# A change to a kernel

A Trainium2 kernel in Tile. Each change is traced through the code before it is run; then its result is given, and at the end why.

## The inputs

From the reference program:

~~~python
D_MODEL = 1024
BATCH = 1
SEQ = 1024
DEPTH = 2
HEAD_DIM = 64
FOX_HEADS = 8
FOX_WIDTH = FOX_HEADS * HEAD_DIM
POOL_GROUPS = 4
POOL_WINDOWS = (2, 4, 8, 16)
POOL_WIDTH = D_MODEL - FOX_WIDTH
POOL_GROUP_DIM = POOL_WIDTH // POOL_GROUPS
Q_BLOCK = 128
IN_COLS = 4 * FOX_WIDTH + FOX_HEADS + POOL_WIDTH
SPLITS = (FOX_WIDTH, 2 * FOX_WIDTH, 3 * FOX_WIDTH, 4 * FOX_WIDTH, 4 * FOX_WIDTH + FOX_HEADS)
RWKV_HEADS = D_MODEL // HEAD_DIM
DECAY_LORA = 64
AAA_LORA = 64
MV_LORA = 32
GATE_LORA = 160
D_FF = -(-(8 * D_MODEL) // (3 * 256)) * 256
RMS_EPS = 1e-6
GN_EPS = 64e-5
N_EVEN = (DEPTH + 1) // 2
N_ODD = DEPTH // 2
kernel_name = 'fox_pool_rwkv7_hybrid_trunk'
_drawn_inputs = setup_inputs
def setup_inputs(seed: int = 0) -> dict:
    key = jax.random.key(seed)
    keys = jax.random.split(key, 40)
    counter = [0]
    f32 = jnp.float32
    def nk():
        counter[0] += 1
        return keys[counter[0] - 1]
    def nrm(shape, scale):
        return jax.random.normal(nk(), shape, f32) * scale
    def gain(shape):
        return 1.0 + 0.1 * jax.random.normal(nk(), shape, f32)
    D, F, ne, no = D_MODEL, D_FF, N_EVEN, N_ODD
    return {
        'x': nrm((BATCH, SEQ, D), 1.0),
        'mix_norm': gain((DEPTH, D)),
        'ffn_norm': gain((DEPTH, D)),
        'ffn_w_gate': nrm((DEPTH, D, F), D ** -0.5),
        'ffn_w_up': nrm((DEPTH, D, F), D ** -0.5),
        'ffn_w_down': nrm((DEPTH, F, D), F ** -0.5),
        'hy_w_in': nrm((ne, D, IN_COLS), D ** -0.5),
        'hy_f_bias': 2.0 + 0.5 * jax.random.normal(nk(), (ne, FOX_HEADS), f32),
        'hy_q_gain': gain((ne, HEAD_DIM)),
        'hy_k_gain': gain((ne, HEAD_DIM)),
        'hy_pool_w': nrm((ne, POOL_GROUPS, POOL_GROUP_DIM, POOL_GROUP_DIM), POOL_GROUP_DIM ** -0.5),
        'hy_pool_scale': gain((ne, POOL_WIDTH)),
        'hy_w_out': nrm((ne, D, D), D ** -0.5),
        'rw_mu': jax.random.uniform(nk(), (no, 6, D), f32),
        'rw_w_r': nrm((no, D, D), D ** -0.5),
        'rw_w_k': nrm((no, D, D), D ** -0.5),
        'rw_w_v': nrm((no, D, D), D ** -0.5),
        'rw_w0': nrm((no, D), 0.5),
        'rw_w1': nrm((no, D, DECAY_LORA), D ** -0.5),
        'rw_w2': nrm((no, DECAY_LORA, D), 0.5 * DECAY_LORA ** -0.5),
        'rw_a0': nrm((no, D), 0.5),
        'rw_a1': nrm((no, D, AAA_LORA), D ** -0.5),
        'rw_a2': nrm((no, AAA_LORA, D), 0.5 * AAA_LORA ** -0.5),
        'rw_g1': nrm((no, D, GATE_LORA), D ** -0.5),
        'rw_g2': nrm((no, GATE_LORA, D), GATE_LORA ** -0.5),
        'rw_k_k': gain((no, D)),
        'rw_k_a': gain((no, D)),
        'rw_r_k': nrm((no, RWKV_HEADS, HEAD_DIM), 0.1),
        'rw_ln_w': gain((no, D)),
        'rw_ln_b': nrm((no, D), 0.02),
        'rw_w_o': nrm((no, D, D), D ** -0.5),
        'rw_v0': nrm((max(no - 1, 0), D), 0.5),
        'rw_v1': nrm((max(no - 1, 0), D, MV_LORA), D ** -0.5),
        'rw_v2': nrm((max(no - 1, 0), MV_LORA, D), 0.5 * MV_LORA ** -0.5),
    }
def setup_inputs(seed=0):
    import zlib
    import numpy as np
    out = dict(_drawn_inputs(seed))
    spreads = {}
    factors = {'hy_q_gain': 3.94, 'hy_k_gain': 3.408, 'rw_k_k': 6.645, 'rw_ln_b': 7.658}
    for name, (base, spread) in spreads.items():
        noise = np.random.default_rng([zlib.crc32(name.encode()), seed]).standard_normal(out[name].shape)
        drawn = base * np.exp(spread * noise) if base else spread * noise
        out[name] = __import__('jax').numpy.asarray(drawn.astype(out[name].dtype))
    for name, factor in factors.items():
        out[name] = (out[name] * factor).astype(out[name].dtype)
    return out
~~~

## The kernel

This version passes the check below. Parts that the changes do not touch are left out, as marked.

~~~python
from contextlib import ExitStack
import numpy as np
import concourse.bass as bass
import concourse.tile as tile
from concourse import mybir
from concourse._compat import with_exitstack
F32 = mybir.dt.float32
F32R = mybir.dt.float32r
AF = mybir.ActivationFunctionType
ALU = mybir.AluOpType
AX = mybir.AxisListType
PSUM = bass.MemoryType.PSUM
P = 128
D = 1024
KT = 8
S = 1024
HN = 512
# ... lines 18 to 39 left out
FC = {}
_c = 0
for _n, _w in (("maskT", 128), ("maskQ", 128), ("icnt", 64), ("blk8", 1024)):
    FC[_n] = _c
# ... lines 44 to 49 left out
    same = (i[:, None] // 64) == (i[None, :] // 64)
# ... lines 51 to 61 left out
class K:
    pass
# ... lines 64 to 71 left out
def rd(ap):
    return ap.bitcast(F32)
def setup(ctx, tc, k):
# ... lines 75 to 77 left out
    k.ps = ctx.enter_context(tc.tile_pool(name="ps", bufs=1, space=PSUM))
    k.uid = 0
    k.cc = k.const.tile([P, NCC], F32, tag="cc", name="cc")
    k.cv = k.const.tile([P, NCV], F32, tag="cv", name="cv")
    k.eps = k.const.tile([P, 2], F32, tag="eps", name="eps")
# ... lines 83 to 88 stand in the diff
def cst(k, n, w=None, p=P):
    w = w or P
    return k.cc[0:p, CC[n]:CC[n] + w]
def cvec(k, n, j=0, p0=0, p1=P):
    return k.cv[p0:p1, CV[n] + j:CV[n] + j + 1]
def nm(k, s):
    k.uid += 1
    return f"{s}_{k.uid}"
# ... lines 97 to 104 left out
def tt(k, e, out, a, b, op):
    (k.nc.vector if e == "V" else k.nc.gpsimd).tensor_tensor(out, a, b, op)
def pst(k, tag, bufs):
    return k.ps.tile([P, HN], F32, tag=tag, name=nm(k, tag), bufs=bufs)
def load_w(k, ap):
# ... lines 110 to 112 left out
    raw = k.wp.tile([P, 1024], F32, tag="wraw", name=nm(k, "wraw"), bufs=k.wbufs)
    hi = k.wp.tile([P, 1024], F32R, tag="whi", name=nm(k, "whi"), bufs=k.wbufs)
    lo = k.wp.tile([P, 1024], F32R, tag="wlo", name=nm(k, "wlo"), bufs=k.wbufs)
    dst = raw[0:p, 0:n]
    if len(ap.shape) == 3:
        dst = dst.rearrange("p (a b) -> p a b", b=ap.shape[2])
# ... lines 119 to 123 left out
def mark(k, label):
    i = k.nc.vector.memset(k.mk, 0.0)
    MARKS.append((int(i.ins.name.split("-")[1]), label))
def mm3(k, out, pairs):
    nc = k.nc
    n = len(pairs)
    for i, ((wh, wl), (xh, xl)) in enumerate(pairs):
# ... lines 131 to 136 stand in the diff
    hi = pool.tile([P, n], F32R, tag=tag, name=nm(k, tag + "h"), bufs=bufs)
    lo = pool.tile([P, n], F32R, tag=tag, name=nm(k, tag + "l"), bufs=bufs)
    copy_to(k, ehi, hi, src)
    tt(k, elo, lo, src, rd(hi), ALU.subtract)
# ... lines 141 to 147 left out
    def tile(self, n):
        return self.pool.tile([P, HN], F32, tag="nt", name=nm(self.k, n), bufs=self.k.ntbufs)
    def add(self, x, esq="A", eacc="V"):
# ... lines 151 to 166 left out
        rs = self.tile("rs")
        nc.scalar.activation(rs, ms, AF.Ln, bias=k.eps[:, 0:1])
        nc.scalar.activation(rs, rs, AF.Exp, scale=-0.5)
        return rs
def fox(k, ins, H, hpool, xpool):
    nc, tc = k.nc, k.tc
    ctx = ExitStack()
    ap_ = ctx.enter_context(tc.tile_pool(name="fox", bufs=1, side="right", reuse_waits="tile"))
    def tmp(n):
        return ap_.tile([P, HN + 16], F32, tag="tmp", name=nm(k, n), bufs=4)
    big = ap_.tile([P, 2, HN], F32, tag="bc", name="fc8", bufs=1).rearrange("p a b -> p (a b)")
    fc = ap_.tile([P, 320], F32, tag="fc", name="fc")
    nc.scalar.dma_start(fc, ins["fconst"][:, 0:320])
    nc.scalar.dma_start(big[0:8], ins["fconst"][0:8, FC["blk8"]:FC["blk8"] + 8 * P])
    identR = ap_.tile([P, P], F32R, tag="identR", name="identR")
    nc.scalar.copy(identR, cst(k, "ident"))
    maskTR = ap_.tile([P, P], F32R, tag="maskTR", name="maskTR")
    nc.scalar.copy(maskTR, fc[:, FC["maskT"]:FC["maskT"] + P])
    maskQR = ap_.tile([P, P], F32R, tag="maskQR", name="maskQR")
    nc.scalar.copy(maskQR, fc[:, FC["maskQ"]:FC["maskQ"] + P])
    gq = ap_.tile([P, 1], F32, tag="gq", name="gq")
# ... lines 188 to 201 stand in the diff
        nc.scalar.activation(az, zb, AF.Abs)
        nc.scalar.activation(az, az, AF.Exp, scale=-1.0)
        nc.scalar.activation(az, az, AF.Ln, bias=1.0)
# ... lines 205 to 207 left out
    ncumT = ap_.tile([P, 8, 8], F32, tag="ncumT", name="ncumT")
    pc = pst(k, "t", 1)
    for j in range(8):
        nc.tensor.transpose(pc[:, 8 * j:8 * j + 8], cum[j // 4][:, P * (j % 4):P * (j % 4) + P], cst(k, "ident")[0:8, 0:8])
    nc.vector.tensor_scalar(ncumT.rearrange("p a b -> p (a b)"), pc[:, 0:64], -1.0, None, ALU.mult)
    cumR = ap_.tile([8, S], F32R, tag="cumR", name="cumR")
    for half in range(2):
        nc.vector.tensor_copy(cumR[:, half * HN:half * HN + HN], cum[half])
    selR = ap_.tile([8, 8 * P], F32R, tag="selR", name="selR")
    nc.vector.tensor_copy(selR, big[0:8])
    KA = [ap_.tile([P, S], F32R, tag=f"KA{a}", name=f"KA{a}") for a in range(2)]
    QA = [ap_.tile([P, S], F32R, tag=f"QA{a}", name=f"QA{a}") for a in range(2)]
    KB = [ap_.tile([P, S], F32R, tag=f"KB{a}", name=f"KB{a}") for a in range(2)]
    QB = [ap_.tile([P, S], F32R, tag=f"QB{a}", name=f"QB{a}") for a in range(2)]
    VH = [ap_.tile([P, 8, P], F32R, tag=f"VH{a}", name=f"VH{a}") for a in range(2)]
    VL = [ap_.tile([P, 8, P], F32R, tag=f"VL{a}", name=f"VL{a}") for a in range(2)]
    for a in range(2):
        own = slice(64 * a, 64 * a + 64)
        oth = slice(64 - 64 * a, 128 - 64 * a)
        nc.gpsimd.memset(QB[a][oth].bitcast(F32), 0.0)
        nc.gpsimd.memset(KB[a][oth].bitcast(F32), 0.0)
        nc.gpsimd.memset(KB[a][64 - 64 * a:72 - 64 * a].bitcast(F32), 1.0)
# ... lines 230 to 247 stand in the diff
                t = ap_.tile([P, HN], F32, tag="a" + which, name=nm(k, "a" + which), bufs=2)
                nc.vector.scalar_tensor_tensor(t, o, g, rs, ALU.mult, ALU.mult)
                getattr(r, which)[half] = t
# ... lines 251 to 283 stand in the diff
                nc.tensor.transpose(pv[:, P * b:P * b + P], r.v[half][:, P * b:P * b + P], cst(k, "ident"))
            pvb = pv.rearrange("p (b c) -> p b c", c=P)
            for a in range(2):
                own = slice(64 * a, 64 * a + 64)
# ... lines 288 to 364 stand in the diff
            else:
                nc.gpsimd.tensor_copy(u[:, 0:16], prev[:, HN:HN + 16])
            nc.scalar.copy(u[:, 16:], o)
            prev = u
            cur, lo = u, 0
            pp = [tmp("pa"), tmp("pb")]
            for st in range(g + 1):
                sh = 1 << st
                dst = pp[st % 2]
                lo += sh
                nc.gpsimd.tensor_tensor(dst[:, lo:], cur[:, lo:], cur[:, lo - sh:16 + HN - sh], ALU.add)
                cur = dst
            t = ap_.tile([P, HN], F32, tag="pt", name=nm(k, "pp"), bufs=2)
            n0 = 0
            if half == 0:
                n0 = 16
                nc.gpsimd.tensor_tensor(t[:, 0:16], cur[:, 16:32], fc[:, FC["icnt"] + 16 * g:FC["icnt"] + 16 * g + 16], ALU.mult)
                nc.gpsimd.tensor_tensor(t[:, 0:16], t[:, 0:16], u[:, 16:32], ALU.subtract)
            nc.vector.scalar_tensor_tensor(t[:, n0:], cur[:, 16 + n0:], 1.0 / w, u[:, 16 + n0:], ALU.mult, ALU.subtract)
            ph = ap_.tile([P, HN], F32R, tag="ph", name=nm(k, "pph"), bufs=2)
            pl = ap_.tile([P, HN], F32R, tag="pl", name=nm(k, "ppl"), bufs=2)
# ... lines 386 to 410 stand in the diff
    nc = k.nc
    rs = norm.rstd()
    for kt in range(KT):
# ... lines 414 to 420 stand in the diff
        acts = {}
        for fb in range(fb0, fb0 + n):
            w = load_w(k, ins[f"wg{L}"][fb])
# ... lines 424 to 437 stand in the diff
        last = gi == len(groups) - 1
        if last:
            order = [(m, half) for half in halves for m in range(8)]
        else:
            order = [(m, half) for m in range(8) for half in halves]
        cur = None
        for m, half in order:
            if cur != m:
# ... lines 446 to 452 stand in the diff
        fb0 += n
EXP_M05 = 0.6065306597126334
class Rwkv:
    def __init__(self, k, ins, dram):
        self.k, self.ins, self.dram = k, ins, dram
        self.d = {}
    def dt(self, n):
        if n not in self.d:
            self.d[n] = self.dram.tile([P, HN], F32, tag=n, name=n, bufs=1)
        return self.d[n]
    def norm(self, half, rs, x, hp):
        k, nc = self.k, self.k.nc
        hs = []
        for kt in range(KT):
# ... lines 467 to 475 left out
    def mix(self, i, hs, mp, tp):
        k, nc = self.k, self.k.nc
        out = []
        for kt in range(KT):
            h = hs[kt]
            t = tp.tile([P, HN], F32, tag="ht", name=nm(k, "mt"), bufs=2)
            nc.scalar.activation(t, h[:, 0:HN], AF.Copy, scale=cvec(k, f"mu{i}", kt))
            nc.vector.scalar_tensor_tensor(t, h[:, 1:], k.om[:, 8 * i + kt:8 * i + kt + 1], t, ALU.mult, ALU.add)
            out.append(split(k, mp, "mx", self.mx_bufs, t, "A", "G"))
        return out
    def spill(self, tp, src, n, func=None, **kw):
        k, nc = self.k, self.k.nc
        t = tp.tile([P, HN], F32, tag="sg", name=nm(k, "ev"), bufs=k.sgbufs)
        nc.scalar.activation(t, src, func or AF.Copy, **kw)
        nc.scalar.dma_start(self.dt(n), t)
    def loras(self, half, hd, mp, tp):
        k, nc, ins = self.k, self.k.nc, self.ins
# ... lines 493 to 499 stand in the diff
            l = tp.tile([P, HN], F32R, tag="nt", name=nm(k, "lol"), bufs=k.ntbufs)
            nc.scalar.copy(h[0:m], t[0:m])
# ... lines 502 to 521 stand in the diff
        for i, n in ((2, "k"), (3, "v"), (0, "r")):
            mx = self.mix(i, hd, mp, tp)
# ... lines 524 to 530 stand in the diff
        self.cp = cp
        self.msk = cp.tile([P, 2, 64], F32, tag="msk", name="msk")
        nc.sync.dma_start(self.msk, self.ins["rconst"])
# ... lines 534 to 536 left out
        self.S = cp.tile([P, 8, 64], F32, tag="S", name="S")
# ... lines 538 to 547 left out
    def job(self, grp, half):
# ... lines 549 to 553 left out
        BT, KTT, VT = (big(n) for n in ("BT", "KT", "VT"))
        Pc = cp.tile([P, 8, 4], F32, tag="Pc", name=nm(k, "Pc"), bufs=2)
        ident = cst(k, "ident")
# ... lines 557 to 562 stand in the diff
            nc.vector.tensor_tensor_scan(L, self.rst, sg, 0.0, ALU.mult, ALU.add)
# ... lines 564 to 569 left out
            kr = self.load(f"k{p}_{half}")
            sq = self.t2("sq")[:, 0:HN]
# ... lines 572 to 577 stand in the diff
            nc.scalar.activation(ri, ri, AF.Exp, scale=-0.5)
            kn = self.t2("kn")[:, 0:HN]
            nc.vector.scalar_tensor_tensor(kn, kr, cvec(k, "k_k", p), ri, ALU.mult, ALU.mult)
            nc.gpsimd.tensor_tensor(c3(AL[:, i]), c3(kn), ep[:, :, 0:64], ALU.mult)
            a = self.load(f"a{p}_{half}")
            ta = self.t2("ta")[:, 0:HN]
# ... lines 584 to 593 left out
            kt = self.t2("kt")[:, 0:HN]
            nc.gpsimd.tensor_tensor(kt, kp, en, ALU.mult)
            v = self.load(f"v{p}_{half}")
            rkw = cp.tile([P, P], F32, tag="rkw", name=nm(k, "rkw"), bufs=2)
# ... lines 598 to 603 stand in the diff
            al, rt = AL[:, i], RT[:, i]
            for lhs, rhs, dst, mi in ((be, al, XT, 0), (kt, al, AK, 0), (be, rt, RB, 1), (kt, rt, RK, 1)):
                sc = pst(k, "s", 2)
                for c in range(8):
                    cs = slice(64 * c, 64 * c + 64)
# ... lines 609 to 614 stand in the diff
                    sl = slice(P * t, P * t + P)
                    if w is None:
                        nc.tensor.transpose(pt[:, sl], src[:, sl], ident)
                    else:
                        nc.tensor.matmul(pt[:, sl], src[:, sl], w, start=True, stop=True)
                p4 = pt.rearrange("p (t h d) -> p t h d", h=2, d=64)
                d4 = dst[:, i].rearrange("p (t c d) -> p t c d", c=2, d=64)
# ... lines 622 to 634 stand in the diff
            pv = pd[:, 0:n * j].rearrange("p (a b) -> p a b", b=j)
# ... lines 636 to 641 stand in the diff
        for q in range(4):
            qs = slice(32 * q, 32 * q + 32)
            d = 32 * (q % 2)
# ... lines 645 to 651 stand in the diff
                for p0 in (0, 64):
                    nc.tensor.matmul(gps[p0 + 32:p0 + 64, 32 * u:32 * u + 32], xt[p0:p0 + 32, 16 * b + u, 32:64],
                                     t11[p0:p0 + 32, 16 * b + u], start=True, stop=True, tile_position=(p0, p0 + 32))
            g = self.t2("g")[:, 0:HN]
# ... lines 656 to 661 stand in the diff
                    nc.tensor.matmul(xps[p0:p0 + 32, 32 * u:32 * u + 32], g[p0 + 32:p0 + 64, 32 * u:32 * u + 32],
                                     xt[p0 + 32:p0 + 64, 16 * b + u, 32:64], start=True, stop=True, tile_position=(p0 + 32, p0))
# ... lines 664 to 670 stand in the diff
            cols = lambda i: slice(64 * i, 64 * i + 64)
# ... lines 672 to 681 left out
            at = lambda T: (lambda hs, i: T[hs, i, cs])
            st = lambda hs, i: S[hs, i]
            z = pst(k, "s", 2)
# ... lines 685 to 695 stand in the diff
            for i in range(4):
                for hs in HS:
                    nc.tensor.matmul(yp[hs, cols(i)], S[hs, i], RT[hs, i, cs], start=True, stop=False)
                for hs in HS:
                    nc.tensor.matmul(yp[hs, cols(i)], VT[hs, i, cs], RK[hs, i, cs], start=False, stop=False)
                for hs in HS:
                    nc.tensor.matmul(yp[hs, cols(i)], us[hs, cols(i)], RB[hs, i, cs], start=False, stop=True)
# ... lines 703 to 709 stand in the diff
            ms = pst(k, "t", 1)
            nc.tensor.matmul(ms, bones, sq, start=True, stop=True)
            rs = self.t2("rs")[:, 0:HN]
# ... lines 713 to 715 left out
            g = self.load(f"g{p}_{half}")
            t = self.t2("gn")[:, 0:HN]
            nc.vector.scalar_tensor_tensor(t, RT[:, i], cvec(k, "ln_w", p), rs, ALU.mult, ALU.mult)
# ... lines 719 to 728 stand in the diff
    "w_in": (20, P, 1024), "wf": (P, 64), "pool_w": (4, P, P), "w_out": (8, P, 1024),
    "w_r": (8, P, 1024), "w_k": (8, P, 1024), "w_v": (8, P, 1024), "w_o": (8, P, 1024), "rconst": (P, 2, 64),
    "w1": (P, 512), "a1": (P, 512), "g1a": (P, 1024), "g1b": (P, 256),
# ... lines 732 to 735 left out
def build(ctx, tc, ins, outs, dbg=None, stop=99):
# ... lines 737 to 741 left out
    dram = ctx.enter_context(tc.tile_pool(name="dram", bufs=1, space=bass.MemoryType.DRAM))
    H = [[None] * KT for _ in range(2)]
    X = [[None] * KT for _ in range(2)]
    xT = ins["xT"]
    def rpool(c, n, side="right"):
        return c.enter_context(tc.tile_pool(name=n, bufs=1, side=side, reuse_waits="tile"))
    def dump(n, m, half, t):
        if dbg and n in dbg:
            nc.sync.dma_start(dbg[n][m * P:(m + 1) * P, half * HN:half * HN + HN], t)
    def toks(half):
        return slice(half * HN, half * HN + HN)
    cw = ExitStack()
    k.wp, k.wbufs = rpool(cw, "wp"), 2
    use_ln_exp(k)
    cx, ch = ExitStack(), ExitStack()
    xpool = rpool(cx, "xpool", "left")
# ... lines 758 to 760 left out
    tp = rpool(c0, "tp0")
    for half in range(2):
        x, n = [], Norm(k, tp)
        for kt in range(KT):
# ... lines 765 to 772 left out
    for kt in range(8):
        for half in range(2):
# ... lines 775 to 783 left out
    tp = rpool(c2, "tp")
    gp = rpool(cg, "gp")
    rot = Rot("VG")
    norms = [Norm(k, tp) for _ in range(2)]
    sp = {}
    mark(k, "oproj0 ")
    for half in range(2):
        for kt in (4, 5, 6, 7, 0, 1, 2, 3):
            sp[kt, half] = split(k, gp, "g", k.gbufs, y[kt][half], "A", rot())
    for half in range(2):
# ... lines 794 to 800 stand in the diff
            norms[half].add(x, "A", "G")
    mark(k, "nrm ")
    for half in range(2):
        make_h(k, norms[half], "ffn0", X[half], hpool, tp, H[half])
    rw = Rwkv(k, ins, dram)
    norms = [Norm(k, tp) for _ in range(2)]
    def after0(half, m):
        norms[half].add(X[half][m], "A", "G")
# ... lines 809 to 857 stand in the diff
            t = tp.tile([P, HN], F32, tag="ht", name=nm(k, "yl"), bufs=2)
            nc.sync.dma_start(t, rw.dt(f"y{kt}_{half}"))
            sp.append(split(k, gp, "h", k.hbufs, t, "A", "G"))
        norm = Norm(k, tp)
# ... lines 862 to 868 stand in the diff
            norm.add(x, "A", "G")
        mark(k, f"ffn1{half} ")
# ... lines 871 to 877 stand in the diff
def layout(inputs):
# ... lines 879 to 935 left out
    ins = {
        n: nc.dram_tensor(f"in_{n}_dram", arrays[f"in_{n}_dram"].shape, F32, kind="ExternalInput").ap()
        for n in (a[3:-5] for a in arrays)
    }
# ... lines 940 to 944 left out
~~~

## The check

Each version is built for the chip and then run in the instruction-level simulator with its race detector on. The run must end, and the outputs must be finite and agree with the reference within bounds. A version can fail by a data race, a semaphore race, a deadlock, NaN or inf, wrong values, a read of memory that it has not written, or a refusal by the build. The simulator fills memory that was never written with NaN and refuses most reads of bytes that still belong to an earlier tile. Tile gives a tile its slot at its first write; tiles of one tag take their slots in the order in which the code first writes them, while other ready work may be reordered; a deadlock over slots is found when the kernel is built.

## Change 1, to the kernel above

~~~diff
--- before.py
+++ after.py
@@ -83,6 +83,7 @@
     nc.gpsimd.memset(k.eps[:, 0:1], RMS_EPS)
     nc.gpsimd.memset(k.eps[:, 1:2], GN_EPS)
     k.mk = k.const.tile([1, 1], F32, tag="mk", name="mk")
+    k.r_att, k.r2, k.r3 = 1.8, 1.0, 3.0
     k.whi_rot = Rot("A")
     k.wlo_rot = Rot("GV")
     k.dq = Rot("S")
@@ -131,6 +132,26 @@
         nc.tensor.matmul(out, wh, xh, start=(i == 0), stop=False)
         nc.tensor.matmul(out, wh, xl, start=False, stop=False)
         nc.tensor.matmul(out, wl, xh, start=False, stop=(i == n - 1))
+        yield 3
+def run(gen):
+    while True:
+        try:
+            next(gen)
+        except StopIteration as e:
+            return e.value
+def chain(*gens):
+    for g in gens:
+        yield from g
+def weave(main, fill, ratio):
+    credit = 0.0
+    for c in main:
+        credit += c * ratio
+        while credit > 0:
+            f = next(fill, None)
+            if f is None:
+                credit = -1e9
+            else:
+                credit -= f
 def blk(hl, j, w=P):
     return (hl[0][:, j * w:(j + 1) * w], hl[1][:, j * w:(j + 1) * w])
 def split(k, pool, tag, bufs, src, ehi, elo, n=HN):
@@ -188,14 +209,14 @@
     nc.vector.tensor_scalar(gq, cvec(k, "q_gain"), 0.125, None, ALU.mult)
     def project(hl, half, m=P):
         o = pst(k, "mm", 3)
-        mm3(k, o[0:m], [(blk(hl, kt, m), H[half][kt]) for kt in range(KT)])
+        yield from mm3(k, o[0:m], [(blk(hl, kt, m), H[half][kt]) for kt in range(KT)])
         return o
     wf = load_w(k, ins["wf"])
     cum = [tmp("cum")[0:8, 0:HN] for _ in range(2)]
     one8 = ap_.tile([8, HN], F32, tag="cumR", name="one8")
     nc.vector.memset(one8, 1.0)
     for half in range(2):
-        z = project(wf, half, 8)
+        z = run(project(wf, half, 8))
         zb = tmp("zb")[0:8, 0:HN]
         nc.vector.tensor_scalar(zb, z[0:8], cvec(k, "f_bias", 0, 0, 8), None, ALU.add)
         az = tmp("az")[0:8, 0:HN]
@@ -230,18 +251,21 @@
         nc.gpsimd.memset(VH[a][:, :, oth].bitcast(F32), 1.0)
         nc.gpsimd.memset(VL[a][:, :, oth].bitcast(F32), 0.0)
     y = {}
+    R = [K() for _ in range(4)]
     def prep(p):
-        r = K()
+        mark(k, f"prep{p} ")
+        r = R[p]
         r.q = [None, None]
         r.k = [None, None]
         for which, base, g in (("k", 4, cvec(k, "k_gain")), ("q", 0, gq)):
             hl = load_w(k, ins["w_in"][base + p])
             for half in range(2):
-                o = project(hl, half)
+                o = yield from project(hl, half)
                 sq = tmp("asq")[:, 0:HN]
                 nc.scalar.activation(sq, o, AF.Square)
                 ms = pst(k, "t", 1)
                 nc.tensor.matmul(ms, cst(k, "bones"), sq, start=True, stop=True)
+                yield 4
                 rs = tmp("ars")[:, 0:HN]
                 nc.scalar.activation(rs, ms, AF.Ln, bias=k.eps[:, 0:1])
                 nc.scalar.activation(rs, rs, AF.Exp, scale=-0.5)
@@ -251,33 +275,21 @@
         hl = load_w(k, ins["w_in"][8 + p])
         r.v = []
         for half in range(2):
-            o = project(hl, half)
+            o = yield from project(hl, half)
             v = ap_.tile([P, HN], F32, tag="av", name=nm(k, "av"), bufs=2)
             nc.scalar.copy(v, o)
             r.v.append(v)
-        return r
-    def gate(p, r):
         hl = load_w(k, ins["w_in"][12 + p])
-        r.e = []
+        y[p] = []
         for half in range(2):
-            o = project(hl, half)
-            e = ap_.tile([P, HN], F32, tag="aog", name=nm(k, "aog"), bufs=2)
+            o = yield from project(hl, half)
+            e = xpool.tile([P, HN], F32, tag="x", name=nm(k, "y"), bufs=16)
             nc.scalar.activation(e, o, AF.Exp, scale=-1.0)
             nc.scalar.activation(e, e, AF.Ln, bias=1.0)
-            r.e.append(e)
-    def assemble(p, r):
-        for a in range(2):
-            own = slice(64 * a, 64 * a + 64)
-            oth = slice(64 - 64 * a, 128 - 64 * a)
-            for half in range(2):
-                sl = slice(half * HN, half * HN + HN)
-                kt_, qt_ = r.k[half], r.q[half]
-                nc.scalar.copy(KA[a][own, sl], kt_[own])
-                nc.vector.tensor_tensor(KA[a][oth, sl], kt_[own], rd(KA[a][own, sl]), ALU.subtract)
-                nc.vector.tensor_copy(KB[a][own, sl], kt_[own])
-                nc.scalar.copy(QA[a][own, sl], qt_[own])
-                nc.vector.tensor_copy(QA[a][oth, sl], qt_[own])
-                nc.vector.tensor_tensor(QB[a][own, sl], qt_[own], rd(QA[a][own, sl]), ALU.subtract)
+            y[p].append(e)
+    def assemble(p):
+        mark(k, f"asm{p} ")
+        r = R[p]
         for half in range(2):
             pv = pst(k, "t", 1)
             for b in range(4):
@@ -288,77 +300,111 @@
                 nc.scalar.copy(VH[a][:, 4 * half:4 * half + 4, own], pvb[:, :, own])
                 nc.vector.tensor_tensor(VL[a][:, 4 * half:4 * half + 4, own], pvb[:, :, own],
                                         rd(VH[a][:, 4 * half:4 * half + 4, own]), ALU.subtract)
-    def attend(p, r):
-        ys = [xpool.tile([P, HN], F32, tag="x", name=nm(k, "y"), bufs=16) for _ in range(2)]
-        y[p] = ys
+            yield 4
         for a in range(2):
-            h = 2 * p + a
             own = slice(64 * a, 64 * a + 64)
             oth = slice(64 - 64 * a, 128 - 64 * a)
-            bc = ap_.tile([P, S], F32, tag="bc", name=nm(k, "bc"), bufs=1)
             for half in range(2):
                 sl = slice(half * HN, half * HN + HN)
-                pb = pst(k, "t", 1)
-                nc.tensor.matmul(pb, selR[:, P * h:P * h + P], cumR[:, sl], start=True, stop=True)
-                nc.scalar.copy(bc[:, sl], pb)
-            mx = ap_.tile([P, 2, 8], F32, tag="mx", name=nm(k, "mx"), bufs=2)
-            nc.vector.memset(mx[:, 1, 0:4], -3e38)
-            for i in range(8):
-                n = (i + 1) * P
-                for c in range(0, n, HN):
-                    w = min(HN, n - c)
-                    s = pst(k, "s", 2)
-                    last = c + w == n
-                    nc.tensor.matmul(s[:, 0:w], QA[a][:, P * i:P * i + P], KA[a][:, c:c + w], start=True, stop=not last)
-                    if last:
-                        nc.tensor.matmul(s[:, w - P:w], identR, maskQR, start=False, stop=True)
-                    nc.vector.tensor_tensor_reduce(s[:, 0:w], s[:, 0:w], bc[:, c:c + w], 1.0, -3e38, ALU.add, ALU.max,
-                                                   mx[:, c // HN, i:i + 1])
-            m = ap_.tile([P, 8], F32, tag="m", name=nm(k, "m"), bufs=2)
-            nc.vector.tensor_tensor(m, mx[:, 0], mx[:, 1], ALU.max)
-            pm = pst(k, "t", 1)
-            nc.tensor.transpose(pm[0:8, 0:P], m, cst(k, "ident"))
-            nc.vector.tensor_tensor(
-                QB[a][64 - 64 * a:72 - 64 * a, :].rearrange("p (b c) -> p b c", c=P),
-                pm[0:8, 0:P].unsqueeze(1).broadcast_to([8, 8, P]),
-                rd(selR).rearrange("p (b c) -> p b c", c=P), ALU.mult)
+                kt_, qt_ = r.k[half], r.q[half]
+                nc.scalar.copy(KA[a][own, sl], kt_[own])
+                nc.vector.tensor_tensor(KA[a][oth, sl], kt_[own], rd(KA[a][own, sl]), ALU.subtract)
+                nc.scalar.copy(QA[a][own, sl], qt_[own])
+                nc.vector.tensor_copy(QA[a][oth, sl], qt_[own])
+                nc.gpsimd.tensor_copy(KB[a][own, sl], kt_[own])
+                nc.vector.tensor_tensor(QB[a][own, sl], qt_[own], rd(QA[a][own, sl]), ALU.subtract)
+                yield 4
+    def maxima(p, a):
+        h = 2 * p + a
+        bc = ap_.tile([P, S], F32, tag="bc", name=nm(k, "bc"), bufs=1)
+        for half in range(2):
+            sl = slice(half * HN, half * HN + HN)
+            pb = pst(k, "t", 1)
+            nc.tensor.matmul(pb, selR[:, P * h:P * h + P], cumR[:, sl], start=True, stop=True)
+            nc.scalar.copy(bc[:, sl], pb)
+            yield 1
+        mx = ap_.tile([P, 2, 8], F32, tag="mx", name=nm(k, "mx"), bufs=2)
+        nc.vector.memset(mx[:, 1, 0:4], -3e38)
+        for i in range(8):
+            n = (i + 1) * P
+            for c in range(0, n, HN):
+                w = min(HN, n - c)
+                s = pst(k, "s", 2)
+                last = c + w == n
+                nc.tensor.matmul(s[:, 0:w], QA[a][:, P * i:P * i + P], KA[a][:, c:c + w], start=True, stop=not last)
+                if last:
+                    nc.tensor.matmul(s[:, w - P:w], identR, maskQR, start=False, stop=True)
+                nc.vector.tensor_tensor_reduce(s[:, 0:w], s[:, 0:w], bc[:, c:c + w], 1.0, -3e38, ALU.add, ALU.max,
+                                               mx[:, c // HN, i:i + 1])
+                yield w / HN + (0.5 if last else 0)
+        m = ap_.tile([P, 8], F32, tag="m", name=nm(k, "m"), bufs=2)
+        nc.vector.tensor_tensor(m, mx[:, 0], mx[:, 1], ALU.max)
+        pm = pst(k, "t", 1)
+        nc.tensor.transpose(pm[0:8, 0:P], m, cst(k, "ident"))
+        nc.vector.tensor_tensor(
+            QB[a][64 - 64 * a:72 - 64 * a, :].rearrange("p (b c) -> p b c", c=P),
+            pm[0:8, 0:P].unsqueeze(1).broadcast_to([8, 8, P]),
+            rd(selR).rearrange("p (b c) -> p b c", c=P), ALU.mult)
+        yield 0.5
+    def attend(p):
+        mark(k, f"att{p} ")
+        yield from maxima(p, 0)
+        yield from maxima(p, 1)
+        steps = [(a, hq, j) for a in range(2) for hq in range(2) for j in range(4 * hq + 4)]
+        live = []
+        out = {}
+        def scores(a, hq, j):
+            h = 2 * p + a
             r2 = slice(0, 72) if a == 0 else slice(0, P)
-            for hq in range(2):
-                o = pst(k, "o", 2)
-                nj = 4 * hq + 4
-                for j in range(nj):
-                    q0 = max(j * P, hq * HN)
-                    q1 = (hq + 1) * HN
-                    w = q1 - q0
-                    s = pst(k, "s", 2)
-                    diag = j * P >= hq * HN
-                    nc.tensor.matmul(s[:, 0:w], KA[a][:, P * j:P * j + P], QA[a][:, q0:q1], start=True, stop=False)
-                    nc.tensor.matmul(s[:, 0:w], KB[a][r2, P * j:P * j + P], QB[a][r2, q0:q1], start=False, stop=not diag)
-                    if diag:
-                        nc.tensor.matmul(s[:, 0:P], identR, maskTR, start=False, stop=True)
-                    pt = ap_.tile([P, HN], F32, tag="pt", name=nm(k, "pt"), bufs=2)
-                    nc.scalar.activation(pt[:, 0:w], s[:, 0:w], AF.Exp, bias=ncumT[:, j, h:h + 1])
-                    ph = ap_.tile([P, HN], F32R, tag="ph", name=nm(k, "ph"), bufs=2)
-                    pl = ap_.tile([P, HN], F32R, tag="pl", name=nm(k, "pl"), bufs=2)
-                    nc.vector.tensor_copy(ph[:, 0:w], pt[:, 0:w])
-                    tt(k, k.plo_rot(), pl[:, 0:w], pt[:, 0:w], rd(ph[:, 0:w]), ALU.subtract)
-                    oo = o[:, q0 - hq * HN:HN]
-                    nc.tensor.matmul(oo, VH[a][:, j], ph[:, 0:w], start=(j == 0), stop=False)
-                    nc.tensor.matmul(oo, VH[a][:, j], pl[:, 0:w], start=False, stop=False)
-                    nc.tensor.matmul(oo, VL[a][:, j], ph[:, 0:w], start=False, stop=(j == nj - 1))
+            q0, q1 = max(j * P, hq * HN), (hq + 1) * HN
+            w = q1 - q0
+            s = pst(k, "s", 2)
+            diag = j * P >= hq * HN
+            nc.tensor.matmul(s[:, 0:w], KA[a][:, P * j:P * j + P], QA[a][:, q0:q1], start=True, stop=False)
+            nc.tensor.matmul(s[:, 0:w], KB[a][r2, P * j:P * j + P], QB[a][r2, q0:q1], start=False, stop=not diag)
+            if diag:
+                nc.tensor.matmul(s[:, 0:P], identR, maskTR, start=False, stop=True)
+            pt = ap_.tile([P, HN], F32, tag="pt", name=nm(k, "pt"), bufs=2)
+            nc.scalar.activation(pt[:, 0:w], s[:, 0:w], AF.Exp, bias=ncumT[:, j, h:h + 1])
+            ph = ap_.tile([P, HN], F32R, tag="ph", name=nm(k, "ph"), bufs=2)
+            pl = ap_.tile([P, HN], F32R, tag="pl", name=nm(k, "pl"), bufs=2)
+            nc.vector.tensor_copy(ph[:, 0:w], pt[:, 0:w])
+            tt(k, k.plo_rot(), pl[:, 0:w], pt[:, 0:w], rd(ph[:, 0:w]), ALU.subtract)
+            return a, hq, j, q0, w, ph, pl
+        def values(a, hq, j, q0, w, ph, pl):
+            nj = 4 * hq + 4
+            if j == 0:
+                out[a, hq] = pst(k, "o", 2)
+            o = out[a, hq]
+            oo = o[:, q0 - hq * HN:HN]
+            nc.tensor.matmul(oo, VH[a][:, j], ph[:, 0:w], start=(j == 0), stop=False)
+            nc.tensor.matmul(oo, VH[a][:, j], pl[:, 0:w], start=False, stop=False)
+            nc.tensor.matmul(oo, VL[a][:, j], ph[:, 0:w], start=False, stop=(j == nj - 1))
+            if j == nj - 1:
+                own = slice(64 * a, 64 * a + 64)
+                oth = slice(64 - 64 * a, 128 - 64 * a)
                 den = tmp("den")[:, 0:HN]
                 nc.scalar.activation(den[own], o[oth], AF.Ln)
-                nc.vector.tensor_tensor(den[own], den[own], r.e[hq][own], ALU.add)
+                nc.vector.tensor_tensor(den[own], den[own], y[p][hq][own], ALU.add)
                 nc.scalar.activation(den[own], den[own], AF.Exp, scale=-1.0)
-                nc.vector.tensor_tensor(ys[hq][own], o[own], den[own], ALU.mult)
+                nc.vector.tensor_tensor(y[p][hq][own], o[own], den[own], ALU.mult)
+            return 3 * w / HN
+        for st in steps:
+            live.append(scores(*st))
+            yield 2 * live[-1][4] / HN + 0.3
+            if len(live) > 1:
+                yield values(*live.pop(0))
+        for l in live:
+            yield values(*l)
     def pool_group(g):
         w = 2 << g
+        mark(k, f"pool{g} ")
         hl = load_w(k, ins["w_in"][16 + g])
         pw = load_w(k, ins["pool_w"][g])
         prev = None
         ys = []
         for half in range(2):
-            o = project(hl, half)
+            o = yield from project(hl, half)
             u = tmp("pu")
             if half == 0:
                 nc.gpsimd.memset(u[:, 0:16], 0.0)
@@ -386,25 +432,23 @@
             nc.vector.tensor_copy(ph, t)
             nc.gpsimd.tensor_tensor(pl, t, rd(ph), ALU.subtract)
             o = pst(k, "o", 2)
-            mm3(k, o, [(blk(pw, 0), (ph, pl))])
+            yield from mm3(k, o, [(blk(pw, 0), (ph, pl))])
             yt = xpool.tile([P, HN], F32, tag="x", name=nm(k, "y"), bufs=16)
             nc.scalar.activation(yt, o, AF.Copy, scale=cvec(k, "pool_scale", g))
             ys.append(yt)
         y[4 + g] = ys
     k.plo_rot = Rot("VG")
-    mark(k, "prep0 ")
-    rs = {0: prep(0)}
+    run(prep(0))
+    pools = chain(*(pool_group(g) for g in range(4)))
     for p in range(4):
-        mark(k, f"asm{p} ")
-        assemble(p, rs[p])
-        gate(p, rs[p])
-        mark(k, f"att{p} ")
-        attend(p, rs[p])
+        weave(assemble(p), pools, 1.2)
         if p < 3:
-            mark(k, f"prep{p+1} ")
-            rs[p + 1] = prep(p + 1)
-        mark(k, f"pool{p} ")
-        pool_group(p)
+            f = prep(p + 1)
+            weave(attend(p), f, k.r_att)
+            run(f)
+        else:
+            weave(attend(p), pools, k.r_att)
+            run(pools)
     ctx.close()
     return y
 def make_h(k, norm, gain, x, hpool, tp, out):
@@ -414,7 +458,7 @@
         t = tp.tile([P, HN], F32, tag="ht", name=nm(k, "ht"), bufs=2)
         nc.vector.scalar_tensor_tensor(t, x[kt], cvec(k, gain, kt), rs, ALU.mult, ALU.mult)
         out[kt] = split(k, hpool, "h", k.hbufs, t, "A", "V" if kt % 2 else "G")
-def ffn(k, ins, L, halves, H, X, gp, tp, groups, after):
+def ffn(k, ins, L, halves, H, X, gp, tp, groups, after, silu=True):
     nc = k.nc
     fb0 = 0
     for gi, n in enumerate(groups):
@@ -424,14 +468,20 @@
             sgs = {}
             for half in halves:
                 g = pst(k, "mm", 3)
-                mm3(k, g, [(blk(w, kt), H[half][kt]) for kt in range(KT)])
+                yield from mm3(k, g, [(blk(w, kt), H[half][kt]) for kt in range(KT)])
                 sg = tp.tile([P, HN], F32, tag="sg", name=nm(k, "sg"), bufs=k.sgbufs)
-                nc.scalar.activation(sg, g, AF.Silu)
+                if silu:
+                    nc.scalar.activation(sg, g, AF.Silu)
+                else:
+                    nc.scalar.activation(sg, g, AF.Exp, scale=-1.0)
+                    nc.scalar.activation(sg, sg, AF.Ln, bias=1.0)
+                    nc.scalar.activation(sg, sg, AF.Exp, scale=-1.0)
+                    nc.vector.tensor_tensor(sg, g, sg, ALU.mult)
                 sgs[half] = sg
             w = load_w(k, ins[f"wu{L}"][fb])
             for half in halves:
                 u = pst(k, "mm", 3)
-                mm3(k, u, [(blk(w, kt), H[half][kt]) for kt in range(KT)])
+                yield from mm3(k, u, [(blk(w, kt), H[half][kt]) for kt in range(KT)])
                 t = tp.tile([P, HN], F32, tag="ht", name=nm(k, "act"), bufs=2)
                 nc.vector.tensor_tensor(t, u, sgs[half], ALU.mult)
                 acts[fb, half] = split(k, gp, "g", k.gbufs, t, "A", "V")
@@ -446,7 +496,7 @@
                 w = load_w(k, ins[f"wd{L}"][m][:, fb0:fb0 + n])
                 cur = m
             o = pst(k, "mm", 3)
-            mm3(k, o, [(blk(w, i), acts[fb0 + i, half]) for i in range(n)])
+            yield from mm3(k, o, [(blk(w, i), acts[fb0 + i, half]) for i in range(n)])
             nc.vector.tensor_tensor(X[half][m], o, X[half][m], ALU.add)
             if last:
                 after(half, m)
@@ -493,7 +543,7 @@
         def first(mx, w, m, func):
             hl = load_w(k, w)
             o = pst(k, "mm", 3)
-            mm3(k, o[0:m], [(blk(hl, kt, m), mx[kt]) for kt in range(KT)])
+            yield from mm3(k, o[0:m], [(blk(hl, kt, m), mx[kt]) for kt in range(KT)])
             t = tp.tile([P, HN], F32, tag="ht", name=nm(k, "lt"), bufs=2)
             nc.scalar.activation(t[0:m], o[0:m], func)
             h = tp.tile([P, HN], F32R, tag="nt", name=nm(k, "loh"), bufs=k.ntbufs)
@@ -502,20 +552,20 @@
             nc.vector.tensor_tensor(l[0:m], t[0:m], rd(h[0:m]), ALU.subtract)
             return h[0:m], l[0:m]
         for i, w1, w2, c0, func, n in ((1, "w1", "w2", "w0", AF.Tanh, "s"), (4, "a1", "a2", "a0", AF.Copy, "a")):
-            t = first(self.mix(i, hd, mp, tp), ins[w1], 64, func)
+            t = yield from first(self.mix(i, hd, mp, tp), ins[w1], 64, func)
             hl = load_w(k, ins[w2])
             for m in range(KT):
                 o = pst(k, "mm", 3)
-                mm3(k, o, [((hl[0][0:64, P * m:P * m + P], hl[1][0:64, P * m:P * m + P]), t)])
+                yield from mm3(k, o, [((hl[0][0:64, P * m:P * m + P], hl[1][0:64, P * m:P * m + P]), t)])
                 self.spill(tp, o, f"{n}{m}_{half}", AF.Sigmoid, bias=cvec(k, c0, m))
         mx = self.mix(5, hd, mp, tp)
-        ta = first(mx, ins["g1a"], P, AF.Sigmoid)
-        tb = first(mx, ins["g1b"], 32, AF.Sigmoid)
+        ta = yield from first(mx, ins["g1a"], P, AF.Sigmoid)
+        tb = yield from first(mx, ins["g1b"], 32, AF.Sigmoid)
         ha, hb = load_w(k, ins["g2a"]), load_w(k, ins["g2b"])
         for m in range(KT):
             o = pst(k, "mm", 3)
             sl = slice(P * m, P * m + P)
-            mm3(k, o, [((ha[0][:, sl], ha[1][:, sl]), ta), ((hb[0][0:32, sl], hb[1][0:32, sl]), tb)])
+            yield from mm3(k, o, [((ha[0][:, sl], ha[1][:, sl]), ta), ((hb[0][0:32, sl], hb[1][0:32, sl]), tb)])
             self.spill(tp, o, f"g{m}_{half}")
     def rkv(self, half, hd, mp, tp):
         k = self.k
@@ -524,7 +574,7 @@
             for m in range(KT):
                 hl = load_w(k, self.ins["w_" + n][m])
                 o = pst(k, "mm", 3)
-                mm3(k, o, [(blk(hl, kt), mx[kt]) for kt in range(KT)])
+                yield from mm3(k, o, [(blk(hl, kt), mx[kt]) for kt in range(KT)])
                 self.spill(tp, o, f"{n}{m}_{half}")
     def open_core(self, cp):
         k, nc = self.k, self.k.nc
@@ -557,6 +607,7 @@
         bones = cst(k, "bones")
         c3 = lambda t: t.rearrange("p (c t) -> p c t", t=64)
         HS = (slice(0, 64), slice(64, 128))
+        mark(k, f"job{half}{grp} ")
         for i, p in enumerate(pr):
             sg = self.load(f"s{p}_{half}")
             L = self.t2("L")[:, 0:HN]
@@ -572,6 +623,7 @@
             nc.scalar.activation(sq, kr, AF.Square, scale=cvec(k, "k_k", p))
             ms = pst(k, "t", 1)
             nc.tensor.matmul(ms, bones, sq, start=True, stop=True)
+            yield 6
             ri = self.t2("ri")[:, 0:HN]
             nc.vector.tensor_scalar(ri, ms, 64.0, 1e-24, ALU.mult, ALU.max)
             nc.scalar.activation(ri, ri, AF.Ln)
@@ -598,6 +650,7 @@
             nc.vector.tensor_scalar(rkw, bones, self.vc[:, 1, p:p + 1], None, ALU.mult)
             pb = pst(k, "t", 1)
             nc.tensor.matmul(pb, rkw, rk, start=True, stop=True)
+            yield 6
             bo = self.t2("bo")[:, 0:HN]
             nc.vector.tensor_tensor(bo, pb, v, ALU.mult)
             nc.sync.dma_start(self.dt(f"b{p}_{half}"), bo)
@@ -609,6 +662,7 @@
                     for hs in HS:
                         nc.tensor.matmul(sc[hs, cs], lhs[hs, cs], rhs[hs, cs], start=True, stop=True)
                 nc.vector.tensor_tensor(c3(dst[:, i]), c3(sc), self.msk[:, mi:mi + 1].broadcast_to([P, 8, 64]), ALU.mult)
+                yield 2
             for src, dst, w in ((be, BT, None), (kt, KTT, None), (v, VT, cst(k, "cent"))):
                 pt = pst(k, "o", 2)
                 for t in range(4):
@@ -622,13 +676,14 @@
                 for h in range(2):
                     for ci in range(2):
                         copy_to(k, "AV"[ci], d4[HS[h], :, ci], p4[HS[ci], :, h])
-            yield
+                yield 2
         nu = cp.tile([P, 32, 32], F32, tag="nu", name=nm(k, "nu"), bufs=1)
         xt = XT.rearrange("p i (u t) -> p (i u) t", t=64)
         for q in range(4):
             qs = slice(32 * q, 32 * q + 32)
             d = 32 * (q % 2)
             nc.vector.transpose(nu[qs], xt[qs, :, d:d + 32].rearrange("p u t -> p t u"))
+            yield 5
         for j in range(1, 31):
             n = 31 - j
             pd = cp.tile([P, 256], F32, tag="pd", name=nm(k, "pd"), bufs=1)
@@ -636,6 +691,7 @@
             nc.vector.tensor_tensor(pv, nu[:, j + 1:32, j:j + 1].broadcast_to([P, n, j]),
                                     nu[:, j:j + 1, 0:j].broadcast_to([P, n, j]), ALU.mult)
             nc.vector.tensor_tensor(nu[:, j + 1:32, 0:j], nu[:, j + 1:32, 0:j], pv, ALU.add)
+            yield 0.7 + n * j / 100
         nf = nu.rearrange("p a b -> p (a b)")
         nc.vector.memset(nf[:, 0:1024:33], 1.0)
         t11 = cp.tile([P, 32, 32], F32, tag="t11", name=nm(k, "t11"), bufs=1)
@@ -645,7 +701,7 @@
             nc.vector.transpose(xt[qs, :, d:d + 32].rearrange("p u t -> p t u"), nu[qs])
             if d == 0:
                 nc.vector.transpose(t11[qs].rearrange("p u s -> p s u"), nu[qs].rearrange("p t s -> p s t"))
-        yield
+            yield 7
         for b in range(2):
             gps = pst(k, "s", 2)
             for u in range(16):
@@ -656,6 +712,7 @@
             for ci in range(2):
                 qs = slice(64 * ci + 32, 64 * ci + 64)
                 copy_to(k, "AV"[ci], g[qs], gps[qs])
+            yield 5
             xps = pst(k, "s", 2)
             for u in range(16):
                 for p0 in (0, 64):
@@ -664,7 +721,7 @@
             for ci in range(2):
                 qs = slice(64 * ci, 64 * ci + 32)
                 copy_to(k, "AV"[ci], xt[qs, 16 * b:16 * b + 16, 32:64], xps[qs].rearrange("p (u t) -> p u t", t=32))
-        yield
+            yield 5
         S = self.S[:, 4 * grp:4 * grp + 4]
         for c in range(8):
             cs = slice(64 * c, 64 * c + 64)
@@ -685,11 +742,13 @@
             mms2(z, at(AL), st, at(AK), at(VT), True)
             zs = cp.tile([P, 256], F32, tag="zs", name=nm(k, "zs"), bufs=2)
             nc.vector.tensor_copy(zs, z[:, 0:256])
+            yield 2
             yp = pst(k, "o", 2)
             u = pst(k, "s", 2)
             mms(u, at(XT), lambda hs, i: zs[hs, cols(i)], True, True)
             us = cp.tile([P, 256], F32, tag="us", name=nm(k, "us"), bufs=2)
             nc.vector.tensor_copy(us, u[:, 0:256])
+            yield 2
             usc = lambda hs, i: us[hs, cols(i)]
             sp = pst(k, "o", 2)
             mms2(sp, at(KTT), at(VT), at(BT), usc, True)
@@ -703,7 +762,7 @@
             nc.vector.tensor_tensor(S, sp[:, 0:256].rearrange("p (i v) -> p i v", v=64), S, ALU.add)
             nc.vector.tensor_tensor(S, S, Pc[:, c].unsqueeze(2).broadcast_to([P, 4, 64]), ALU.mult)
             nc.scalar.copy(RT[:, :, cs], yp[:, 0:256].rearrange("p (i v) -> p i v", v=64))
-            yield
+            yield 2
         for i, p in enumerate(pr):
             sq = self.t2("sq")[:, 0:HN]
             nc.scalar.activation(sq, RT[:, i], AF.Square)
@@ -719,10 +778,7 @@
             nc.vector.scalar_tensor_tensor(t, t, cvec(k, "ln_b", p), bo, ALU.add, ALU.add)
             nc.gpsimd.tensor_tensor(t, t, g, ALU.mult)
             nc.sync.dma_start(self.dt(f"y{p}_{half}"), t)
-            yield
-def run(gen):
-    for _ in gen:
-        pass
+            yield 8
 GROUPS = (6, 6, 5, 5)
 SHAPES = {
     "xT": (D, S), "consts": (P, NCC), "fconst": (P, NFC), "cvec": (P, NCV),
@@ -794,7 +850,7 @@
         for m in range(8):
             hl = load_w(k, ins["w_out"][m])
             o = pst(k, "mm", 3)
-            mm3(k, o, [(blk(hl, kt), sp[kt, half]) for kt in (4, 5, 6, 0, 1, 2, 7, 3)])
+            run(mm3(k, o, [(blk(hl, kt), sp[kt, half]) for kt in (4, 5, 6, 0, 1, 2, 7, 3)]))
             x = X[half][m] = xpool.tile([P, HN], F32, tag="x", name=nm(k, "x"), bufs=16)
             nc.sync.dma_start(x, xT[m * P:(m + 1) * P, toks(half)])
             nc.vector.tensor_tensor(x, o, x, ALU.add)
@@ -809,49 +865,44 @@
         nc.sync.dma_start(rw.dt(f"x{m}_{half}"), X[half][m])
         dump("x2", m, half, X[half][m])
     mark(k, "ffn0 ")
-    ffn(k, ins, 0, (0, 1), H, X, gp, tp, (6, 6, 5, 5), after0)
+    run(ffn(k, ins, 0, (0, 1), H, X, gp, tp, (6, 6, 5, 5), after0))
     cg.close()
     ch.close()
-    c3 = ExitStack()
-    rw.mx_bufs, rw.t2_bufs, rw.ld_bufs = 16, 8, 4
+    c3, cm = ExitStack(), ExitStack()
+    rw.mx_bufs, rw.t2_bufs, rw.ld_bufs = 30, 8, 4
     k.hlast = k.const.tile([P, KT], F32, tag="hlast", name="hlast")
     k.om = k.const.tile([P, 48], F32, tag="om", name="om")
     nc.vector.tensor_scalar(k.om, k.cv[:, CV["mu0"]:CV["mu0"] + 48], -1.0, 1.0, ALU.mult, ALU.add)
     hp = rpool(c3, "hp")
-    mp = rpool(c3, "mp")
+    mp = rpool(cm, "mp")
     mark(k, "norm10 ")
     hs = rw.norm(0, norms[0].rstd(), X[0], hp)
     mark(k, "lora0 ")
-    rw.loras(0, hs, mp, tp)
+    run(rw.loras(0, hs, mp, tp))
     mark(k, "rkv0 ")
-    rw.rkv(0, hs, mp, tp)
+    run(rw.rkv(0, hs, mp, tp))
     mark(k, "lora1 ")
     hs = rw.norm(1, norms[1].rstd(), X[1], hp)
-    rw.loras(1, hs, mp, tp)
+    run(rw.loras(1, hs, mp, tp))
+    cm.close()
     cx.close()
     cc = ExitStack()
     use_ln_exp(k)
     rw.open_core(rpool(cc, "core", "left"))
-    for grp in range(2):
-        mark(k, f"job0{grp} ")
-        run(rw.job(grp, 0))
-    mark(k, "rkv1 ")
-    rw.rkv(1, hs, mp, tp)
-    for grp in range(2):
-        mark(k, f"job1{grp} ")
-        run(rw.job(grp, 1))
+    mp = rpool(cm, "mp2")
+    rw.mx_bufs = 16
+    fill = rw.rkv(1, hs, mp, tp)
+    weave(chain(rw.job(0, 0), rw.job(1, 0)), fill, k.r2)
+    run(fill)
+    cm.close()
     c3.close()
     c2.close()
-    if dbg and "y1" in dbg:
-        for p in range(8):
-            for half in range(2):
-                nc.sync.dma_start(dbg["y1"][p * P:(p + 1) * P, toks(half)], rw.dt(f"y{p}_{half}"))
     c4 = ExitStack()
     k.hbufs, k.gbufs, k.ntbufs = 16, 6, 4
     tp = rpool(c4, "tp4")
     gp = rpool(c4, "gp4")
     outT = outs["out"]
-    for half in range(2):
+    def tail(half, silu):
         sp = []
         mark(k, f"oproj1{half} ")
         for kt in range(KT):
@@ -862,7 +913,7 @@
         for m in range(8):
             hl = load_w(k, ins["w_o"][m])
             o = pst(k, "mm", 3)
-            mm3(k, o, [(blk(hl, kt), sp[kt]) for kt in range(KT)])
+            yield from mm3(k, o, [(blk(hl, kt), sp[kt]) for kt in range(KT)])
             x = X[half][m] = gp.tile([P, HN], F32, tag="x4", name=nm(k, "x"), bufs=8)
             nc.sync.dma_start(x, rw.dt(f"x{m}_{half}"))
             nc.vector.tensor_tensor(x, o, x, ALU.add)
@@ -871,7 +922,11 @@
         make_h(k, norm, "ffn1", X[half], gp, tp, H[half])
         def after1(half, m):
             nc.sync.dma_start(outT[m * P:(m + 1) * P, toks(half)], X[half][m])
-        ffn(k, ins, 1, (half,), H, X, gp, tp, (3,) * 7 + (1,), after1)
+        yield from ffn(k, ins, 1, (half,), H, X, gp, tp, (3,) * 7 + (1,), after1, silu)
+    fill = tail(0, False)
+    weave(chain(rw.job(0, 1), rw.job(1, 1)), fill, k.r3)
+    run(fill)
+    run(tail(1, True))
     c4.close()
     cc.close()
     cw.close()
~~~

### Trace

1. The hunks, in order.
   - `setup` adds the ratios `r_att, r2, r3 = 1.8, 1.0, 3.0`.
   - `mm3` becomes a generator yielding 3 per pair. `chain` and `weave` are new, and `run` is moved up and now returns `e.value`.
   - `project` uses `yield from`, and the forget gate uses `run(project(...))`.
   - `prep` becomes a generator. It absorbs the gate, whose result goes to xpool tag "x" (16 slots) in place of "aog".
   - `assemble` is reordered and yields, and KB's copy moves to gpsimd.
   - `attend` is split into `maxima` and a one-step-ahead `scores`/`values` pipeline (tags s, o, pt, ph, pl, tmp).
   - `pool_group` becomes a generator (tags whi/wlo, mm, o, tmp, pt, ph, pl). The four are chained and woven into the assembles and into `attend(3)`.
   - `ffn`, `loras` and `rkv` become generators, and `job`, already one, now yields costs. Silu may be built from Exp and Ln.
   - The RWKV order changes: `rkv` 1 fills jobs (0,0) and (1,0), and `tail(0)` fills jobs (0,1) and (1,1). `mx_bufs` goes from 16 to 30 and then back to 16.

2. Are there generators that are never driven? Each printed `mm3` or `project` call sits under `yield from` or `run`. `run` returns `e.value`, so `z` is the PSUM tile. `weave` leaves unfinished work for a later `run(f)`, `run(pools)` or `run(fill)`. This closes.

3. Operands. `nc.gpsimd.tensor_copy(KB[a][own, sl], kt_[own])` goes SBUF to SBUF. The Trainium skill's PSUM page bars GpSimd only from PSUM, so it is legal. `den[own]` and `y[p][hq][own]` start on the same partition. The gate writes `e` in `prep`, before `values` reads it. Tag "x" takes 4 x 2 gates plus 4 x 2 pool outputs, which is 16. No fault here.

4. PSUM tag "t" has one buffer. `prep` writes `ms`, then does `yield 4`, and `maxima` may next write `pb`. Does `pb` wait forever? The slot frees after the Ln of `ms` into `ars`. That needs a "tmp" slot and the ScalarE, neither of which depends on `pb`. A `den` may come between in tag order, but both `maxima` precede every `den`. No cycle.

5. Tags ph, pl and o when the pools are woven into `attend(3)`. A cycle would need the pool's `ph` to be requested while `live` holds two entries whose first has `j == 0`. In that case `values` must allocate an "o" behind the pool's "o", which itself needs that `ph`.
   - Counting pool steps: per half there are eight project yields, and a ninth step that makes ph and o and yields 3.
   - `assemble` yields 4 six times. 24 x 1.2 = 28.8 of credit against steps of 3 gives 10 steps per assemble, and 40 after four.
   - The ph steps left are 45, 54, 63 and 72, so relative 5, 14, 23 and 32. Relative step n fires once main cost exceeds (n-1) x 3/1.8: 6.67, 21.67, 36.67 and 51.67.
   - Each `maxima` costs 2 + 4.5 + 8.5 + 0.5 = 15.5, so both cost 31. The first two ph steps fall there.
   - Then scores 33.3, scores 35.1, values 38.1: step 23 fires after that `values`. Later the cost passes 49.3 (scores) and 52.3 (values), where step 32 fires.
   - Both land after the `j == 0` values, so these tags close, narrowly.

6. Weight slots. `load_w` takes `bufs=k.wbufs` on "wraw", "whi" and "wlo", with `k.wp, k.wbufs = rpool(cw, "wp"), 2`. No printed line raises it before `fox`. `pool_group` loads two at the start, `hl` and `pw`, and both are read by half 1. So a pool group suspended before its half 1 is done holds both slots, and `prep` loads four more between suspensions. Can `prep` get a slot?

7. First suspension, after `assemble(0)` at pool step 10. Steps 1 to 9 finished half 0 of group 0. Step 10 wrote the half-1 "mm" tile with its first pair. Next `prep(1)` calls `load_w` for k and must wait for a release of `hl`. The remaining seven pairs of half 1 stand later in the code, but they write an "mm" tile that already has its slot, and their weights and H exist. They are ready and may be scheduled ahead. `hl` is released, and `prep(1)` passes its four weights through that one slot. `pw` stays held until half 1's small matmul, which is reached later. No cycle this time.

8. Second suspension, after `assemble(1)` at pool step 20. Group 0 ends with step 18. Step 19 enters group 1, loads `hl` and `pw` (both slots of whi and wlo), and runs the first pair of half 0. Step 20 runs the second pair. The pools then stop, and `weave(attend(1), prep(2), 1.8)` and `run(f)` place all of `prep(2)` in the code before the next pool step.
   - `prep(2)`'s `load_w(k, ins["w_in"][base + p])` needs a third whi tile, so it waits for group 1's `hl` or `pw` to be released.
   - The last reader of `hl` is half 1's `project`, which first writes a new `pst(k, "mm", 3)`. `pw` is last read after that.
   - In tag order that "mm" tile comes after every "mm" tile of `prep(2)`, two per weight block, eight in all.
   - `prep(2)`'s first "mm" tile is written by a matmul reading the very whi tile that is waiting.

9. Does any reordering break this? Half 0's remaining six pairs of group 1 can run ahead, but they do not release `hl`, because half 1 still reads it. Half 1's matmul cannot precede `prep(2)`'s, because tiles of one tag are first written in code order. The three "mm" buffers do not help, since the obstacle is order and not count. The cycle is whi slot → half-1 project → mm order → `prep(2)` project → whi slot, and it is closed on every schedule.

10. Remaining places, briefly. In the RWKV weaves only the filler loads weights, so that cycle cannot recur. Across its yields `tail` holds "mm", weight, tp4 and gp4 tags, and `job` uses s, t and o; `tail` takes "t" too, but only within `make_h`, where nothing yields. The Exp/Ln/Exp form computes the sigmoid and then multiplies by `g`. `load_w`'s body is partly left out, but its tags and counts are printed.

11. Weighing. The step 8 cycle follows from printed counts: 10 pool steps per assemble, two weight slots, and one shared "mm" tag. It does not depend on timing, and slot deadlocks are found at the build, before any data could be wrong. The forecast is a deadlock over the weight slots when `prep(2)` is scheduled. The residual doubt is a left-out line that changes `k.wbufs`.

Verdict before the run: it deadlocks (chance of passing: 6 in 100).

### Result

The version deadlocked.

~~~text
DeadlockException: Deadlock detected!
Tile whi_355_1599 (needed by I-1602, InstTensorCopy from kernel.py::101) is waiting for a slot of tag 'whi' of pool 'wp' (bufs=2); all of that tag's slots are held by whi_346_1574, whi_349_1580.
Tile wraw_449_1962 (needed by I-1965, InstDMACopy from kernel.py::120) is waiting for a slot of tag 'wraw' of pool 'wp' (bufs=2); all of that tag's slots are held by wraw_354_1598, wraw_405_1794.
Tile mx_573_2514 (needed by I-2515, InstMemset from kernel.py::327) is waiting for a slot of tag 'mx' of pool 'fox' (bufs=2); all of that tag's slots are held by mx_382_1706, mx_550_2422.
Tile s_385_1719 (needed by I-1720, InstMatmult from kernel.py::334) is waiting for a slot of tag 's' of pool 'ps' (bufs=2); all of that tag's slots are held by s_383_1708, s_384_1712.
If the tiles on a line above must be live at the same time, raise bufs= for their tag or give some of them another tag.
  line 996, in kernel: with tile.TileContext(nc) as tc:
~~~

## Trying a fix

Step 8 of the trace found this fault. `whi_346` and `whi_349` are group 1's `hl` and `pw`; `whi_355` is the k weight of `prep(2)`. The waits on `wraw_449`, `mx_573` and `s_385` follow. Holding only `hl` across a suspension leaves one slot for `prep`.

~~~diff
--- before.py
+++ after.py
@@ -401,5 +401,7 @@
         mark(k, f"pool{g} ")
         hl = load_w(k, ins["w_in"][16 + g])
-        pw = load_w(k, ins["pool_w"][g])
+        pwr = ap_.tile([P, P], F32, tag="pwr", name=nm(k, "pwr"), bufs=1)
+        nc.sync.dma_start(pwr, ins["pool_w"][g])
+        pw = split(k, ap_, "pw", 2, pwr, "A", "G", P)
         prev = None
         ys = []
~~~

A suspended pool group now keeps one slot of `whi` and `wlo`, so the four weights of `prep` pass through the other and the cycle opens. The new tags take 1.5 KiB per partition, less than the 4 KiB that the removed `aog` freed. The half-0 `u` still holds one of four `tmp` slots, which leaves three. The doubt lies later: 30 `mx` buffers and the woven RWKV phases have not yet been shown to build. Chance of passing: 66 in 100.

The patched version passed the check.

The pass confirms that `pool_group` may stay suspended on `hl` alone, and that 30 `mx` buffers and the woven RWKV phases build; the patched version was not run on a chip. The patch cures the fault and adds no ordering between the stages. It gives up little: the extra `pwr`/`pw` space, while `prep` still shares two weight slots with a suspended `hl`. Of the three suspensions over a `prep`, the half-0 `u` is held at those after steps 10 and 30, not at the one after step 20. No other printed place needs mending.

## Why change 1 failed

The rule, given with the check, is that tiles of one tag are first written in code order. A slot whose release stands behind another shared tag's later tile cannot free for a tile needed before it. The earlier passing kernel also loaded both weights, but a plain `pool_group(p)` call finished before any other load.

On a chip. The build stops while the instructions are being ordered, so no program exists and nothing reaches a chip.

The trace in hindsight. Step 8 decided it, and step 9 closed the cycle through the "mm" order; both hold. The result settles step 11's doubt about a changed `k.wbufs`: the message prints bufs=2. The stop at `prep(2)` also fits step 7, since `prep(1)` got through. The patched version keeps the pool's yields and step counts, and the weaves of steps 4, 5 and 10, as they were. Its pass agrees with those closings, though it does not test step 5's narrow count by itself.

To carry over. When a kernel's stages become woven generators, count at which step each one is suspended and which slots it then holds; if the slots left are too few for the other stage, and the release stands behind tiles of another shared tag that themselves need the missing slot, the build deadlocks.
